# Triangular-inverse levels of the delta-rule mixer: T obtained by transposing U, with a longer side schedule and a new order of mixed tiles for the output projection

A Trainium2 kernel in raw Bass, reviewed for correctness before it was run.

## The reference

~~~python
import jax, jax.numpy as jnp
from jax import lax
import numpy as np
D_MODEL = 2048
BATCH = 1
SEQ = 256
DEPTH = 2
CHUNK = 64
N_EVEN = (DEPTH + 1) // 2
N_ODD = DEPTH // 2
A_HEADS = 8
A_DK = 128
A_DV = 128
A_CONV = 4
B_GROUPS = 8
B_DG = 128
B_BLOCK = 128
A_QK = A_HEADS * A_DK
A_V = A_HEADS * A_DV
B_W = B_GROUPS * B_DG
A_QKV = 2 * A_QK + A_V
IN_COLS = A_QKV + A_V + 2 * A_HEADS + 2 * B_W
MIX_W = A_V + B_W
C_WIDTH = 31
D_FF = 4 * D_MODEL
EPS = 1e-6
kernel_name = "hybrid_deltanet_gmlp_conformer_block"
def rmsnorm(x, g):
    xf = x.astype(jnp.float32)
    y = xf * lax.rsqrt(jnp.mean(xf * xf, axis=-1, keepdims=True) + EPS)
    return (y * g.astype(jnp.float32)).astype(x.dtype)
def layernorm(x, g, b):
    xf = x.astype(jnp.float32)
    mu = jnp.mean(xf, axis=-1, keepdims=True)
    xc = xf - mu
    y = xc * lax.rsqrt(jnp.mean(xc * xc, axis=-1, keepdims=True) + EPS)
    return (y * g.astype(jnp.float32) + b.astype(jnp.float32)).astype(x.dtype)
def l2norm(x):
    return x * lax.rsqrt(jnp.sum(x * x, axis=-1, keepdims=True) + EPS)
def causal_dwconv(x, w):
    k = w.shape[0]
    return lax.conv_general_dilated(
        x, w[:, None, :].astype(x.dtype), window_strides=(1,), padding=[(k - 1, 0)],
        dimension_numbers=("NWC", "WIO", "NWC"), feature_group_count=x.shape[-1])
def gated_delta_rule(q, k, v, g, beta):
    bsz, seq, heads, dk = q.shape
    dv = v.shape[-1]
    n = seq // CHUNK
    def chunks(t):
        return jnp.moveaxis(t.astype(jnp.float32).reshape(bsz, n, CHUNK, heads, -1), 3, 1)
    q = chunks(q) * (dk ** -0.5)
    k = chunks(k)
    v = chunks(v)
    g = jnp.moveaxis(g.astype(jnp.float32).reshape(bsz, n, CHUNK, heads), 3, 1)
    beta = jnp.moveaxis(beta.astype(jnp.float32).reshape(bsz, n, CHUNK, heads), 3, 1)
    g = jnp.cumsum(g, axis=-1)
    tri = jnp.tril(jnp.ones((CHUNK, CHUNK), dtype=bool))
    strict = jnp.tril(jnp.ones((CHUNK, CHUNK), dtype=bool), -1)
    eye = jnp.eye(CHUNK, dtype=jnp.float32)
    decay = jnp.exp(jnp.where(tri, g[..., :, None] - g[..., None, :], -jnp.inf))
    k_beta = k * beta[..., None]
    v_beta = v * beta[..., None]
    a = jnp.einsum("bhnid,bhnjd->bhnij", k_beta, k) * decay
    a = jnp.where(strict, a, 0.0) + eye
    rhs = jnp.concatenate([v_beta, k_beta * jnp.exp(g)[..., None]], axis=-1)
    sol = lax.linalg.triangular_solve(a, rhs, left_side=True, lower=True, unit_diagonal=True)
    u = sol[..., :dv]
    w = sol[..., dv:]
    attn = jnp.einsum("bhnid,bhnjd->bhnij", q, k) * decay
    q_dec = q * jnp.exp(g)[..., None]
    k_tail = k * jnp.exp(g[..., -1:] - g)[..., None]
    g_last = jnp.exp(g[..., -1])
    xs = tuple(jnp.moveaxis(t, 2, 0) for t in (attn, q_dec, k_tail, u, w, g_last))
    def step(state, inp):
        attn_c, qd_c, kt_c, u_c, w_c, gl_c = inp
        v_new = u_c - jnp.einsum("bhck,bhkv->bhcv", w_c, state)
        o_c = (jnp.einsum("bhck,bhkv->bhcv", qd_c, state)
               + jnp.einsum("bhij,bhjv->bhiv", attn_c, v_new))
        state = state * gl_c[..., None, None] + jnp.einsum("bhck,bhcv->bhkv", kt_c, v_new)
        return state, o_c
    s0 = jnp.zeros((bsz, heads, dk, dv), jnp.float32)
    _, o = lax.scan(step, s0, xs)
    return jnp.transpose(o, (1, 0, 3, 2, 4)).reshape(bsz, seq, heads, dv)
def even_mixer(h, w_in, conv_w, a_log, dt_bias, o_norm, ln_g, ln_b, w_s, b_s, w_out):
    bsz, seq, _ = h.shape
    proj = h @ w_in.astype(h.dtype)
    cuts = [int(c) for c in np.cumsum([A_QKV, A_V, A_HEADS, A_HEADS, B_W])]
    qkv, z, b_raw, a_raw, u_raw, v_raw = jnp.split(proj, cuts, axis=-1)
    qkv = jax.nn.silu(causal_dwconv(qkv, conv_w))
    q, k, v = jnp.split(qkv, [A_QK, 2 * A_QK], axis=-1)
    q = l2norm(q.astype(jnp.float32).reshape(bsz, seq, A_HEADS, A_DK))
    k = l2norm(k.astype(jnp.float32).reshape(bsz, seq, A_HEADS, A_DK))
    v = v.reshape(bsz, seq, A_HEADS, A_DV)
    beta = jax.nn.sigmoid(b_raw.astype(jnp.float32))
    g = -jnp.exp(a_log.astype(jnp.float32)) * jax.nn.softplus(
        a_raw.astype(jnp.float32) + dt_bias.astype(jnp.float32))
    o = gated_delta_rule(q, k, v, g, beta)
    o = rmsnorm(o, o_norm) * jax.nn.silu(z.astype(jnp.float32).reshape(bsz, seq, A_HEADS, A_DV))
    out_a = o.reshape(bsz, seq, A_V).astype(h.dtype)
    u = jax.nn.gelu(u_raw, approximate=False)
    vg = jax.nn.gelu(v_raw, approximate=False).reshape(bsz, seq, B_GROUPS, B_DG)
    vg = layernorm(vg, ln_g.reshape(B_GROUPS, B_DG), ln_b.reshape(B_GROUPS, B_DG))
    vg = vg.reshape(bsz, seq // B_BLOCK, B_BLOCK, B_GROUPS, B_DG)
    pos = np.arange(B_BLOCK)
    mask = (pos[None, :] // CHUNK) <= (pos[:, None] // CHUNK)
    w_masked = jnp.where(mask, w_s, 0.0).astype(h.dtype)
    mixed = jnp.einsum("gij,bmjgc->bmigc", w_masked, vg) + b_s.T.astype(h.dtype)[None, None, :, :, None]
    out_b = u * mixed.reshape(bsz, seq, B_W)
    return jnp.concatenate([out_a, out_b], axis=-1) @ w_out.astype(h.dtype)
def conformer_conv(h, pw1, pw1_b, dw, dw_b, ln_g, ln_b, pw2, pw2_b):
    z = h @ pw1.astype(h.dtype) + pw1_b.astype(h.dtype)
    z = z[..., :D_MODEL] * jax.nn.sigmoid(z[..., D_MODEL:])
    z = causal_dwconv(z, dw) + dw_b.astype(h.dtype)
    z = jax.nn.silu(layernorm(z, ln_g, ln_b))
    return z @ pw2.astype(h.dtype) + pw2_b.astype(h.dtype)
def sq_relu_mlp(h, w1, w2):
    a = jax.nn.relu(h @ w1.astype(h.dtype))
    return (a * a) @ w2.astype(h.dtype)
def setup_inputs(seed: int = 0) -> dict:
    key = jax.random.key(seed)
    ks = iter(jax.random.split(key, 40))
    def nrm(shape, scale):
        return jax.random.normal(next(ks), shape, jnp.float32) * scale
    def gain(shape):
        return 1.0 + nrm(shape, 0.05)
    dt = jnp.exp(jax.random.uniform(next(ks), (N_EVEN, A_HEADS), jnp.float32,
                                    np.log(1e-3), np.log(1e-1)))
    return {
        "x": nrm((BATCH, SEQ, D_MODEL), 1.0),
        "e_norm": gain((N_EVEN, D_MODEL)),
        "e_w_in": nrm((N_EVEN, D_MODEL, IN_COLS), D_MODEL ** -0.5),
        "e_conv_w": nrm((N_EVEN, A_CONV, A_QKV), A_CONV ** -0.5),
        "e_a_log": jnp.log(jax.random.uniform(next(ks), (N_EVEN, A_HEADS), jnp.float32, 1.0, 16.0)),
        "e_dt_bias": dt + jnp.log(-jnp.expm1(-dt)),
        "e_o_norm": gain((N_EVEN, A_DV)),
        "e_ln_g": gain((N_EVEN, B_W)),
        "e_ln_b": nrm((N_EVEN, B_W), 0.02),
        "e_w_s": nrm((N_EVEN, B_GROUPS, B_BLOCK, B_BLOCK), B_BLOCK ** -0.5),
        "e_b_s": gain((N_EVEN, B_GROUPS, B_BLOCK)),
        "e_w_out": nrm((N_EVEN, MIX_W, D_MODEL), MIX_W ** -0.5),
        "o_norm": gain((N_ODD, D_MODEL)),
        "o_pw1": nrm((N_ODD, D_MODEL, 2 * D_MODEL), D_MODEL ** -0.5),
        "o_pw1_b": nrm((N_ODD, 2 * D_MODEL), 0.02),
        "o_dw": nrm((N_ODD, C_WIDTH, D_MODEL), C_WIDTH ** -0.5),
        "o_dw_b": nrm((N_ODD, D_MODEL), 0.02),
        "o_ln_g": gain((N_ODD, D_MODEL)),
        "o_ln_b": nrm((N_ODD, D_MODEL), 0.02),
        "o_pw2": nrm((N_ODD, D_MODEL, D_MODEL), D_MODEL ** -0.5),
        "o_pw2_b": nrm((N_ODD, D_MODEL), 0.02),
        "f_norm": gain((DEPTH, D_MODEL)),
        "f_w1": nrm((DEPTH, D_MODEL, D_FF), D_MODEL ** -0.5),
        "f_w2": nrm((DEPTH, D_FF, D_MODEL), D_FF ** -0.5),
        "final_norm": gain((D_MODEL,)),
    }
def reference(x, e_norm, e_w_in, e_conv_w, e_a_log, e_dt_bias, e_o_norm, e_ln_g, e_ln_b,
              e_w_s, e_b_s, e_w_out, o_norm, o_pw1, o_pw1_b, o_dw, o_dw_b, o_ln_g, o_ln_b,
              o_pw2, o_pw2_b, f_norm, f_w1, f_w2, final_norm):
    for layer in range(DEPTH):
        i = layer // 2
        if layer % 2 == 0:
            x = x + even_mixer(rmsnorm(x, e_norm[i]), e_w_in[i], e_conv_w[i], e_a_log[i],
                               e_dt_bias[i], e_o_norm[i], e_ln_g[i], e_ln_b[i], e_w_s[i],
                               e_b_s[i], e_w_out[i])
        else:
            x = x + conformer_conv(rmsnorm(x, o_norm[i]), o_pw1[i], o_pw1_b[i], o_dw[i],
                                   o_dw_b[i], o_ln_g[i], o_ln_b[i], o_pw2[i], o_pw2_b[i])
        x = x + sq_relu_mlp(rmsnorm(x, f_norm[layer]), f_w1[layer], f_w2[layer])
    return rmsnorm(x, final_norm)
_drawn_inputs = setup_inputs
def setup_inputs(seed=0):
    import zlib
    import numpy as np
    out = dict(_drawn_inputs(seed))
    spreads = {}
    factors = {'e_ln_g': 3.197,
     'e_ln_b': 8.0,
     'e_b_s': 2.762,
     'o_norm': 3.056,
     'o_pw1_b': 6.868,
     'o_dw_b': 4.007,
     'o_ln_g': 2.755,
     'o_ln_b': 8.0,
     'o_pw2_b': 5.099,
     'e_o_norm': 4.338}
    for name, (base, spread) in spreads.items():
        noise = np.random.default_rng([zlib.crc32(name.encode()), seed]).standard_normal(out[name].shape)
        drawn = base * np.exp(spread * noise) if base else spread * noise
        out[name] = __import__('jax').numpy.asarray(drawn.astype(out[name].dtype))
    for name, factor in factors.items():
        out[name] = (out[name] * factor).astype(out[name].dtype)
    return out
~~~

## The kernel before

This version passed the check below.

Parts that the change does not touch are left out, as marked.

~~~python
from contextlib import ExitStack
import concourse.bass as bass
from concourse import mybir
from concourse.alu_op_type import AluOpType as ALU
F32 = mybir.dt.float32
F32R = mybir.dt.float32r
ACT = mybir.ActivationFunctionType
AX = mybir.AxisListType.X
P = 128
D = 2048
T = 256
KT = D // P
TT = T // P
H = 8
HH = 4
C = 64
NQ = 4
NB = 16
WD = 31
CH_K = 4
CH_N = 512
CH = CH_K * CH_N
RAW = 2
HALF = CH // 2
SPLIT = 4
G_QKVZ, G_UV, G_WOUT, G_MLP0, G_PW1, G_PW2, G_MLP1, G_END = 0, 8, 12, 16, 48, 56, 60, 92
NEVER = 1 << 30
GATES_START, BLOCK_START, BLOCK_TIME = 32, 59, 33
AT = {"tok": 0, "gb": 8, "feat": 10, "attn": 12, "t_prod": 14, "levels": 15, "w": 27, "v": 28, "s": 29, "o": 31}
UV_ROWS, UV_MIX = 6, 12
NARROW_BANK = [0, 2] * 6 + [0, 4, 6, 4]
UNSPLIT = G_PW2 - G_PW1
WARM = 12
EPS = 1e-6
ACT_TAPS, BLOCK_TAPS, PIVOT_TILE, PIVOT_AT = 24, 8, 8, 5
BLOCKS = ACT_TAPS // BLOCK_TAPS
RING = 4
DVE_TAPS = WD - ACT_TAPS
PRE = 2 * KT
POOLED = 13
OUT_TILES = [(0, 4), (4, 8), (8, 12), (12, 14), (14, 16)]
MIX_ORDER = [0, 1, 2, 3, 8, 9, 10, 11, 12, 13, 4, 5, 6, 7, 14, 15]
QKVZ_AT = [0, 8, 16, 24, 4, 12, 20, 28]
LEVELS = 6
CONSTS = ["ident", "ones", "upto", "fill", "strict", "lev0t"] + [f"lev{i}" for i in range(1, LEVELS + 1)]
PARAMS, _at = {}, 0
for _n, _w in (("e_norm", KT), ("f_norm0", KT), ("o_norm", KT), ("f_norm1", KT), ("final_norm", KT),
               ("pw1_b", 2 * KT), ("dw_b", KT), ("ln_g", KT), ("ln_b", KT), ("pw2_b", KT),
               ("head_norm", 1), ("a_log", H), ("dt_bias", H), ("eps", 1), ("eps_q", 1)):
    PARAMS[_n] = (_at, _at + _w)
    _at += _w
N_PARAMS = _at
def splits_on(G, k):
    if not isinstance(G, int):
        return True
    half = 8 * G + 11 + k
    return half < 8 * G_PW1 or 8 * G_PW2 <= half < 8 * G_END and G >= G_PW2
def build(nc, xt, wts, pw1, w_ba, consts, params, conv_w, dw, rows, w_s, pw_hi, pw_lo, out):
    with ExitStack() as ctx:
        def sb(name, shape, dt=F32):
            return ctx.enter_context(nc.sbuf_tensor(name, shape, dt))
        def sem(name):
            return ctx.enter_context(nc.semaphore(name))
        used = (nc.sbuf_base + 63) // 64 * 64
        sb("arena", [P, 8192 + 4096 + 32])
        xg = nc.alloc_sbuf_tensor_at("xg", [P, KT, 2, T], F32R, offset=used)
        x = nc.alloc_sbuf_tensor_at("x", [P, KT, T], F32, offset=used + 32768)
        x_space = nc.alloc_sbuf_tensor_at("x_space", [P, 8, 512], F32, offset=used + 32768)
        hid_at = (nc.sbuf_base + 63) // 64 * 64
        sb("hid_arena", [P, 8192 + 16])
        hid = nc.alloc_sbuf_tensor_at("hid", [P, KT, 2, T], F32R, offset=hid_at)
        prods = nc.alloc_sbuf_tensor_at("prods", [P, RING, BLOCK_TAPS, T], F32, offset=hid_at)
# ... lines 73 to 97 left out
        ps = ctx.enter_context(nc.psum_tensor("ps", [P, 8, 512], F32))
# ... lines 99 to 108 left out
        zwin = work[:, 2 * KT * T:2 * KT * T + 4 * (T + 32)].rearrange("p (n t) -> p n t", t=T + 32)
        def bank(b):
            return ps[:, b, :].rearrange("p (h c) -> p h c", h=HH)
        def per_head(ap):
# ... lines 113 to 139 left out
        s = {n: sem(n) for n in (
            "wba_hi", "wba_ready", "ba_prod", "ba_cross", "ba_sum", "beta", "softplus", "g", "gc_prod", "gates",
            "qkvz_raw", "qkvz_ready", "uv_ready",
            "tok", "tok_sq", "ss", "root", "normed", "q_decayed", "lg", "gb", "kb_copy", "decay_in", "decay",
            "feat_dve", "feat", "feat_act", "attn", "attn_copy", "inv0", "t_prod",
            "t_copy", "y_prod", "z", "ut_prod", "u_copy",
            "w_prod", "w_copy",
            "v_prod", "v_copy", "s_prod", "state",
# ... lines 148 to 157 left out
        for later, first in (("sq_k", "knT"), ("sq_q", "kbT"), ("C", "kn"), ("U", "qn"), ("T", "kb"), ("Z", "knT"),
                             ("wT", "kbT"), ("v_new", "qnT"), ("o_sq", "decay"), ("o_n", "kd"),
                             ("gate_out", "kt")):
            buf[later] = buf[first]
        ut = x_space[:, 2:4, :]
        u_act, v_act = (acts[:, 2 * i:2 * i + 2, :] for i in range(2))
        v_rows, v_sq = (acts[:, 8 + 2 * i:10 + 2 * i, :].rearrange("p g (m c) -> p (g m) c", m=TT) for i in range(2))
# ... lines 165 to 173 left out
        def twice(ap):
            return ap.unsqueeze(2).to_broadcast([P, 2, TT, P])
        def tok(m):
            return slice(P * m, P * m + P)
        def woven(tokens):
# ... lines 179 to 246 left out
        def _(pool):
            for i in range(4):
                if i == 0:
                    pool.wait_ge(s["tok"], 2)
                else:
                    pool.wait_ge(s["gm_out"], i)
# ... lines 253 to 275 left out
        def _(act):
            side = []
            def copy(dst, src):
                return nc.scalar.activation(dst, src, ACT.Copy)
            def high_part(G, i, skipped=0):
# ... lines 281 to 295 left out
            def copy_cross(G, par, bias=None, skipped=0):
# ... lines 297 to 301 left out
                if bias is None:
                    copy(cross[:], src).then_inc(cross_ready, 1)
                    return
                for t in range(CH_K):
                    ins = nc.scalar.activation(cross[:, t, :], src[:, t, :], ACT.Identity, bias=bias[:, t:t + 1])
                ins.then_inc(cross_ready, 1)
            def norm_part(e, j, xw, between):
# ... lines 309 to 316 left out
                if j is not None:
                    act.wait_ge(xg_raw, e + 1)
                    copy(xg[:, 4 * j:4 * j + 4, 0, :], total[:]).then_inc(xg_hi, 1)
            def root(n, at=7):
                act.wait_ge(ms_ready, n + 1)
# ... lines 322 to 325 left out
            for j in range(4):
                act.wait_ge(xg_raw, j + 1)
                copy(xg[:, 4 * j:4 * j + 4, 0, :], total[:]).then_inc(xg_hi, 1)
                for i in range(2 * j, 2 * j + 2):
                    high_part(0, i)
# ... lines 331 to 337 left out
            act.wait_ge(table_in, 48)
            copy(wba[:, :, 0, :], wba_raw[:]).then_inc(s["wba_hi"], 1)
            split(0, 0)
            root(0)
# ... lines 342 to 350 left out
            def gate_steps():
                yield GATES_START + 1
                act.wait_ge(s["ba_prod"], 1)
                copy(flat_small[:, 0:32].rearrange("p (m c) -> p m c", m=TT),
                     ps[:, 6, 0:128].rearrange("p (m c) -> p m c", m=TT)[:, :, NB:2 * NB]).then_inc(s["ba_cross"], 1)
                nc.scalar.activation(flat_small[:, 128:130], ps[:, 6, 128:130], ACT.Sqrt, scale=1.0 / D,
                                     bias=eps).then_inc(s["ba_cross"], 1)
                yield GATES_START + 5
                act.wait_ge(s["ba_sum"], 1)
                nc.scalar.activation(gates[:, 0], gates[:, 5], ACT.Sigmoid).then_inc(s["beta"], 1)
                nc.scalar.activation(gates[:, 1], gates[:, 6], ACT.Abs).then_inc(act_step, 1)
                yield GATES_START + 7
                act.wait_ge(act_step, 1)
                nc.scalar.activation(flat_small[:, 136:144], param("a_log"), ACT.Exp).then_inc(s["softplus"], 1)
                nc.scalar.activation(gates[:, 2], gates[:, 1], ACT.Exp, scale=-1.0).then_inc(act_step, 1)
                yield GATES_START + 9
                act.wait_ge(act_step, 2)
                nc.scalar.activation(gates[:, 1], gates[:, 2], ACT.Ln, bias=1.0).then_inc(s["softplus"], 1)
                yield GATES_START + 19
                act.wait_ge(s["g"], 2)
                nc.scalar.activation(gates[:, 3], gates[:, 2], ACT.Exp).then_inc(s["gates"], 1)
                nc.scalar.activation(gates[:, 4], gates[:, 4], ACT.Exp).then_inc(s["gates"], 1)
            qkvz(0)
            side = [stream(gate_steps())]
            qkvz(1)
            qkvz(2)
            def mixer_a():
                for b in range(4):
                    hh, m = b // 2, b % 2
                    start = BLOCK_START + BLOCK_TIME * b
                    yield start + AT["tok"]
                    act.wait_ge(s["tok"], b + 1)
                    nc.scalar.activation(buf["sq_k"], bank(4), ACT.Square)
                    nc.scalar.activation(buf["sq_q"], bank(5), ACT.Square).then_inc(s["tok_sq"], 1)
                    yield start + AT["tok"] + 1
                    act.wait_ge(s["ss"], b + 1)
                    nc.scalar.activation(sm(1, 4), sm(0, 4), ACT.Sqrt, bias=eps)
                    nc.scalar.activation(sm(1, 8)[:, 4:8], sm(0, 8)[:, 4:8], ACT.Sqrt, scale=float(P), bias=eps_q).then_inc(s["root"], 1)
                    yield start + AT["gb"]
                    act.wait_ge(s["gb"], b + 1)
                    copy(buf["kbT"], bank(6)).then_inc(s["kb_copy"], 1)
                    act.wait_ge(s["decay_in"], b + 1)
                    nc.scalar.activation(buf["decay"], buf["lg"], ACT.Exp).then_inc(s["decay"], 1)
                    yield start + AT["feat"]
                    act.wait_ge(s["feat"], b + 1)
                    copy(buf["qnT"], bank(4)).then_inc(s["feat_act"], 1)
                    if m:
                        copy(buf["qdT"], bank(5)).then_inc(s["feat_act"], 1)
                    yield start + AT["t_prod"]
                    act.wait_ge(s["t_prod"], b + 1)
                    copy(buf["T"], bank(5)).then_inc(s["t_copy"], 1)
                    for lev in range(1, LEVELS):
                        yield start + AT["levels"] + 2 * lev - 1
                        act.wait_ge(s["ut_prod"], LEVELS * b + lev)
                        copy(ut, ps[:, 4:6, :]).then_inc(s["t_copy"], 1)
                    yield start + AT["levels"] + 2 * LEVELS - 1
                    act.wait_ge(s["ut_prod"], LEVELS * b + LEVELS)
                    copy(buf["U"], bank(4)).then_inc(s["u_copy"], 1)
                    if m:
                        yield start + AT["w"]
                        act.wait_ge(s["w_prod"], hh + 1)
                        nc.scalar.activation(buf["wT"], bank(5), ACT.Copy, scale=-1.0).then_inc(s["w_copy"], 1)
                    yield start + AT["v"]
                    act.wait_ge(s["v_prod"], b + 1)
                    copy(buf["v_new"], bank(6)).then_inc(s["v_copy"], 1)
                    yield start + AT["s"]
                    act.wait_ge(s["s_prod"], b + 1)
                    nc.scalar.activation(buf["o_sq"], bank(4), ACT.Square).then_inc(s["o_sq"], 1)
                    act.wait_ge(s["o_ss"], b + 1)
                    nc.scalar.activation(sm(3, 4), sm(2, 4), ACT.Sqrt, scale=1.0 / P, bias=eps).then_inc(s["o_root"], 1)
                    yield start + AT["o"]
                    act.wait_ge(s["gated"], b + 1)
                    copy(hid[:, 4 * hh:4 * hh + 4, 0, tok(m)], buf["gate_out"]).then_inc(s["mix_hi"], 1)
            def mixer_b():
                for i in range(4):
                    start = 16 * (G_UV + i + 1)
                    yield start + UV_ROWS + 1
                    act.wait_ge(s["gv_center"], i + 1)
                    nc.scalar.activation(v_sq, v_rows, ACT.Square).then_inc(s["gv_sq"], 1)
                    act.wait_ge(s["gv_ss"], i + 1)
                    nc.scalar.activation(sm(6, 4), sm(5, 4), ACT.Sqrt, scale=1.0 / P, bias=eps).then_inc(s["gv_root"], 1)
                    yield start + UV_MIX
                    act.wait_ge(s["gm_out"], i + 1)
                    copy(hid[:, 8 + 2 * i:10 + 2 * i, 0, :], v_act).then_inc(s["gm_hi"], 1)
            side = [stream(mixer_a()), stream(mixer_b())]
            for G in range(3, G_UV):
                qkvz(G)
            for G in range(G_UV, G_WOUT):
# ... lines 439 to 443 left out
                else:
                    act.wait_ge(s["tok"], 2)
                nc.scalar.activation(u_act, total[:, 0:2, :], ACT.Gelu)
                nc.scalar.activation(v_act, total[:, 2:4, :], ACT.Gelu).then_inc(s["uv_ready"], 1)
# ... lines 448 to 452 left out
            for j in range(4):
                G = G_WOUT + j
                split(G, 0, 1)
                if j < 3:
                    x_piece(j + 1)
                norm_part(4 + j, j, x[:, 4 * j:4 * j + 4, :], lambda: split(G, 2))
                split(G, 3, 4, 5, 6, 7)
            side = []
# ... lines 461 to 465 left out
            def pre_high_part(q, j):
# ... lines 467 to 474 left out
                act.wait_ge(pre_hi_out[p], 16 * (4 * q + j // 2 + 1))
                copy(pre_hi[p][:], pre_raw[p][:]).then_inc(pre_high, 1)
            def mlp(base, layer, q, last, last_norm):
                skipped = UNSPLIT * layer
                for j in range(4):
                    G = base + 8 * q + j
# ... lines 481 to 483 left out
                    act.wait_ge(hid_raw, n + 1)
                    copy(hid[:, 4 * j:4 * j + 4, 0, :], padded[:, :, 0:T]).then_inc(hid_hi, 1)
                    split(G, 3, 4, 5, skipped=skipped)
                    if layer == 0:
                        pre_high_part(q, j)
                    split(G, 6, 7, skipped=skipped)
                for j in range(3 if last_norm else 4):
                    G = base + 8 * q + 4 + j
                    copy_cross(G, j % 2, skipped=skipped)
                    split(G, 0, 1, skipped=skipped)
                    if last:
                        e = 8 + 8 * layer + j
                        norm_part(e, None if layer or j > 1 else j, x[:, 4 * j:4 * j + 4, :],
                                  lambda: split(G, 2, skipped=skipped))
                    if last_norm:
                        for t in range(4 * j, 4 * j + 4):
# ... lines 500 to 571 left out
            for j in range(4):
# ... lines 573 to 577 left out
                act.wait_ge(s["ln_act"], j + 1)
                copy(hid[:, 4 * j:4 * j + 4, 0, :], conv[:, 4 * j:4 * j + 4, :]).then_inc(hid_hi, 1)
                if j:
                    for i in range(2 * j + 2, 2 * j + 4):
                        high_part(G_PW2, i, UNSPLIT)
            high_part(G_PW2, 10, UNSPLIT)
            for j in range(4):
                G = G_PW2 + j
                copy_cross(G, G % 2, bias=param("pw2_b")[:, 4 * j:4 * j + 4], skipped=UNSPLIT)
                split(G, 0, 1, skipped=UNSPLIT)
                norm_part(12 + j, j, x[:, 4 * j:4 * j + 4, :], lambda: split(G, 2, skipped=UNSPLIT))
                split(G, 3, 4, 5, 6, 7, skipped=UNSPLIT)
            root(3)
# ... lines 591 to 597 left out
            for n in range(4):
                if n < 3:
                    act.wait_ge(half_free, SPLIT + 8 * (G_END - 1 - UNSPLIT) + 2 * n + 2)
                    copy(cross[:, n, :], ps[:, 4 + n, T:2 * T]).then_inc(s["last_cross"], 1)
                act.wait_ge(s["last_x"], n + 1)
                nc.scalar.activation(padded[:, n, 0:T], x[:, 12 + n, :], ACT.Square).then_inc(s["last_sq"], 1)
# ... lines 604 to 607 left out
        def _(dve):
# ... lines 609 to 631 left out
            def leave_psum(G, par, skipped=0):
# ... lines 633 to 635 left out
                dve.wait_ge(banks_free, G + 3)
            def products(G):
                dve.wait_ge(half_free, SPLIT + 8 * G + 8)
                return in_order(ps[:, NARROW_BANK[G]:NARROW_BANK[G] + 2, :].rearrange("p b (n t) -> p (b n) t", t=T))
# ... lines 640 to 703 left out
            def qkvz(G):
                t0 = QKVZ_AT[G]
                if t0 >= 24:
                    ins = tt(halves(acts[:, t0:t0 + 4, :]), products(G), halves(by_token(rms[:], 4)), ALU.mult)
                    ins.then_inc(banks_free, 1)
                    dve.wait_ge(banks_free, G + 3)
                    split(G, 0, 1, 2, 3, 4, 5, 6, 7)
                    return
                if G:
                    dve.wait_ge(s["qkvz_raw"], G - G // 4)
                tt(halves(padded[:, :, 3:3 + T]), products(G), halves(by_token(rms[:], 4)), ALU.mult).then_inc(banks_free, 1)
                dve.wait_ge(banks_free, G + 3)
                for k in range(4):
# ... lines 717 to 729 left out
            def gate_steps():
                yield GATES_START + 3
                dve.wait_ge(s["ba_cross"], 2)
                ba = ps[:, 6, 0:128].rearrange("p (m c) -> p m c", m=TT)[:, :, 0:NB]
# ... lines 734 to 741 left out
                ins.then_inc(s["ba_sum"], 1)
                yield GATES_START + 11
                dve.wait_ge(s["softplus"], 2)
                link(stt(gates[:, 1], gates[:, 6], 0.0, gates[:, 1], ALU.max, ALU.add))
                stt(gates[:, 1], gates[:, 1], -1.0, flat_small[:, 136:144].unsqueeze(1).to_broadcast([P, TT, H]),
                    ALU.mult, ALU.mult).then_inc(s["g"], 1)
                yield GATES_START + 17
                dve.wait_ge(s["gc_prod"], 1)
                link(nc.vector.tensor_copy(gates[:, 2], ps[:, 6, 0:16].rearrange("p (m h) -> p m h", m=TT)))
# ... lines 751 to 756 left out
            def mixer_a():
                for b in range(4):
                    hh, m = b // 2, b % 2
                    start = BLOCK_START + BLOCK_TIME * b
                    heads = slice(HH * hh, HH * hh + HH)
                    beta, g, gc, eg, et = (gates[:, i, m, heads] for i in range(5))
# ... lines 763 to 765 left out
                    tt(buf["lg"], all_heads(const("upto")), per_head(g), ALU.mult).then_inc(s["lg"], 1)
                    yield start + AT["tok"]
                    dve.wait_ge(s["tok_sq"], b + 1)
                    nc.vector.tensor_reduce(sm(0, 4), buf["sq_k"], AX, ALU.add)
                    nc.vector.tensor_reduce(sm(0, 8)[:, 4:8], buf["sq_q"], AX, ALU.add).then_inc(s["ss"], 1)
                    tt(buf["vb"], bank(6), per_head(beta), ALU.mult)
                    yield start + AT["tok"] + 2
                    dve.wait_ge(s["root"], b + 1)
                    link(nc.vector.reciprocal(sm(4), sm(1)))
                    tt(buf["kn"], bank(4), per_head(sm(4, 4)), ALU.mult)
                    link(tt(buf["qn"], bank(5), per_head(sm(4, 8)[:, 4:8]), ALU.mult))
                    tt(buf["kb"], buf["kn"], per_head(beta), ALU.mult).then_inc(s["normed"], 1)
                    yield start + AT["tok"] + 3
                    if m:
                        tt(buf["qd"], buf["qn"], per_head(eg), ALU.mult).then_inc(s["q_decayed"], 1)
                    else:
                        tt(buf["kt"], buf["kn"], per_head(et), ALU.mult)
                    yield start + AT["gb"]
                    dve.wait_ge(s["gb"], b + 1)
                    link(tt(buf["lg"], bank(4), per_head(gc), ALU.subtract))
                    tt(buf["lg"], buf["lg"], all_heads(const("fill")), ALU.min).then_inc(s["decay_in"], 1)
                    nc.vector.tensor_copy(buf["knT"], bank(5)).then_inc(s["feat_dve"], 1)
                    if m:
                        dve.wait_ge(s["normed"], b + 1)
                        tt(buf["kd"], buf["kb"], per_head(eg), ALU.mult)
                    yield start + AT["feat"]
                    dve.wait_ge(s["decay"], b + 1)
                    link(tt(buf["decay_s"], buf["decay"], all_heads(const("strict")), ALU.mult))
                    dve.wait_ge(s["feat"], b + 1)
                    link(tt(buf["C"], bank(6), buf["decay_s"], ALU.mult))
                    link(tt(buf["C"], buf["C"], all_heads(const("ident")), ALU.add))
                    tt(buf["U"], buf["C"], all_heads(const("lev0t")), ALU.mult).then_inc(s["inv0"], 1)
                    yield start + AT["attn"]
                    dve.wait_ge(s["attn"], b + 1)
                    tt(buf["attnT"], bank(4), buf["decay"], ALU.mult).then_inc(s["attn_copy"], 1)
                    for lev in range(1, LEVELS + 1):
                        yield start + AT["levels"] + 2 * lev - 2
                        dve.wait_ge(s["y_prod"], LEVELS * b + lev)
                        tt(buf["Z"], bank(6), all_heads(const(f"lev{lev}")), ALU.mult).then_inc(s["z"], 1)
                    yield start + AT["s"]
                    if m == 0:
                        dve.wait_ge(s["s_prod"], b + 1)
                        nc.vector.tensor_copy(buf["state"], bank(5)).then_inc(s["state"], 1)
                    dve.wait_ge(s["o_sq"], b + 1)
                    nc.vector.tensor_reduce(sm(2, 4), buf["o_sq"], AX, ALU.add).then_inc(s["o_ss"], 1)
                    dve.wait_ge(s["o_root"], b + 1)
                    link(nc.vector.reciprocal(sm(7, 4), sm(3, 4)))
                    tt(buf["o_n"], bank(4), per_head(sm(7, 4)), ALU.mult).then_inc(s["o_norm"], 1)
                    yield start + AT["o"]
                    dve.wait_ge(s["o_prod"], b + 1)
                    z0 = 24 + HH * hh
                    dve.wait_ge(s["qkvz_ready"], 4 * hh + 4)
                    stt(buf["gate_out"], bank(6), param("head_norm"), acts[:, z0:z0 + HH, tok(m)], ALU.mult,
                        ALU.mult).then_inc(s["gated"], 1)
                    dve.wait_ge(s["mix_hi"], b + 1)
                    dst = hid[:, HH * hh:HH * hh + HH, :, tok(m)]
                    tt(dst[:, :, 1, :], buf["gate_out"], dst[:, :, 0, :].bitcast(F32), ALU.subtract).then_inc(s["mix_a"], 1)
                    dve.wait_ge(s["mix_a"], b + 1)
            def mixer_b():
                by_row = lambda ap: ap.unsqueeze(2).to_broadcast([P, 2 * TT, P])
                four = lambda ap: ap.rearrange("p (g m) c -> p g m c", m=TT)
                for i in range(4):
                    start = 16 * (G_UV + i + 1)
                    yield start + UV_ROWS
                    dve.wait_ge(s["gv_prod"], i + 1)
                    link(nc.vector.tensor_reduce(sm(8, 4), bank(7), AX, ALU.add))
                    link(nc.vector.tensor_scalar(sm(8, 4), sm(8, 4), 1.0 / P, None, ALU.mult))
                    tt(v_rows, bank(7), by_row(sm(8, 4)), ALU.subtract).then_inc(s["gv_center"], 1)
                    yield start + UV_ROWS + 1
                    dve.wait_ge(rows_in, 64 * (i + 1))
# ... lines 836 to 846 left out
                    mixed = v_act.rearrange("p g (m c) -> p g m c", m=TT)
                    link(tt(mixed, four(bank(7)), twice(b_s2), ALU.add))
                    tt(v_act, v_act, u_act, ALU.mult).then_inc(s["gm_out"], 1)
                    dve.wait_ge(s["gm_hi"], i + 1)
# ... lines 851 to 855 left out
            for G in range(G_UV, G_WOUT):
                if G > G_UV:
                    dve.wait_ge(s["uv_ready"], G - G_UV)
                tt(halves(total[:]), products(G), halves(by_token(rms[:], 4)), ALU.mult).then_inc(banks_free, 1)
                dve.wait_ge(banks_free, G + 3)
                split(G, 0, 1, 2, 3, 4, 5, 6, 7)
            dve.wait_ge(s["uv_ready"], 4)
            for j in range(4):
                G = G_WOUT + j
                dve.wait_ge(x_again[j], 16)
                w = x[:, 4 * j:4 * j + 4, :]
                tt(halves(w), halves(w), products(G), ALU.add).then_inc(banks_free, 1)
                dve.wait_ge(banks_free, G + 3)
                split(G, 0, 1)
# ... lines 870 to 887 left out
            def mlp(base, layer, q, last, gain):
                skipped = UNSPLIT * layer
                for j in range(4):
                    G = base + 8 * q + j
# ... lines 892 to 907 left out
                for j in range(3 if last and layer else 4):
                    G = base + 8 * q + 4 + j
# ... lines 910 to 1050 left out
        def _(pe):
# ... lines 1052 to 1164 left out
            def gate_products():
                yield 19
                mean_squares(0)
                for kt in range(KT):
# ... lines 1169 to 1171 left out
                    for m in range(TT):
                        mm(ps[:, 6, 64 * m:64 * m + 2 * NB], xg[:, kt, 0, tok(m)],
                           wba[:, kt].rearrange("p a b -> p (a b)"), start=(kt == 0 and m == 0), stop=False,
                           skip_group_check=True)
                        mm(ps[:, 6, 64 * m + NB:64 * m + 2 * NB], xg[:, kt, 1, tok(m)], wba[:, kt, 0, :], start=False,
                           stop=(kt == KT - 1), skip_group_check=True)
            narrow_group(0, xg, xg_tiles)
# ... lines 1179 to 1181 left out
            for m in range(TT):
                ins = mm(ps[:, 6, 128 + m:129 + m], ssum[:, tok(m)], const("ones")[:, 0:1], start=True, stop=True)
            ins.then_inc(s["ba_prod"], 1)
            def decay_products():
                yield GATES_START + 14
                pe.wait_ge(s["g"], 1)
                mm(ps[:, 6, 0:16], const("upto"), gates[:, 1].rearrange("p m h -> p (m h)"), start=True, stop=True)
# ... lines 1189 to 1192 left out
            def transposes(b, src):
                for h in range(HH):
                    ins = nc.tensor.transpose(bank(b)[:, h, :], src(h), const("ident"))
                return ins
            def products(b, left, right):
                for h in range(HH):
                    ins = mm(bank(b)[:, h, :], left[:, h, :], right[:, h, :], start=True, stop=True)
                return ins
            def sums(b, left, right, step):
                for h in range(HH):
                    ins = mm(bank(b)[:, h, :], left[:, h, :], right[:, h, :], start=(step == 0 and h == 0),
                             stop=(step == 1), skip_group_check=True)
                return ins
            def mixer_a():
                for b in range(4):
                    hh, m = b // 2, b % 2
                    start = BLOCK_START + BLOCK_TIME * b
                    yield start + AT["tok"]
                    pe.wait_ge(s["qkvz_ready"], 4 * hh + 3)
                    if b:
                        pe.wait_ge(s["gated"], b)
                        pe.wait_ge(s["state"], (b + 1) // 2)
                    else:
                        pe.wait_ge(s["g"], 2)
                    transposes(4, lambda h: acts[:, 8 + HH * hh + h, tok(m)])
                    transposes(5, lambda h: acts[:, HH * hh + h, tok(m)])
                    transposes(6, lambda h: acts[:, 16 + HH * hh + h, tok(m)]).then_inc(s["tok"], 1)
                    yield start + AT["gb"]
                    pe.wait_ge(s["normed"], b + 1)
                    mm(ps[:, 4, :], const("ones"), buf["lg"].rearrange("p h c -> p (h c)"), start=True, stop=True)
                    transposes(5, lambda h: buf["kn"][:, h, :])
                    transposes(6, lambda h: buf["kb"][:, h, :]).then_inc(s["gb"], 1)
                    yield start + AT["feat"]
                    pe.wait_ge(s["feat_dve"], b + 1)
                    pe.wait_ge(s["kb_copy"], b + 1)
                    transposes(4, lambda h: buf["qn"][:, h, :])
                    if m:
                        transposes(5, lambda h: buf["qd"][:, h, :])
                    products(6, buf["knT"], buf["kbT"]).then_inc(s["feat"], 1)
                    yield start + AT["attn"]
                    pe.wait_ge(s["feat_act"], 3 * hh + 2 * m + 1)
                    products(4, buf["knT"], buf["qnT"]).then_inc(s["attn"], 1)
                    yield start + AT["t_prod"]
                    pe.wait_ge(s["inv0"], b + 1)
                    transposes(5, lambda h: buf["U"][:, h, :]).then_inc(s["t_prod"], 1)
                    for lev in range(1, LEVELS + 1):
                        yield start + AT["levels"] + 2 * lev - 2
                        pe.wait_ge(s["t_copy"], LEVELS * b + lev)
                        products(6, buf["C"], buf["T"]).then_inc(s["y_prod"], 1)
                        yield start + AT["levels"] + 2 * lev - 1
                        pe.wait_ge(s["z"], LEVELS * b + lev)
                        if lev == 1:
                            pe.wait_ge(s["attn_copy"], b + 1)
                        ins = products(4, buf["Z"], buf["U"])
                        if lev < LEVELS:
                            ins = products(5, buf["U"], buf["Z"])
                        ins.then_inc(s["ut_prod"], 1)
                    yield start + AT["w"]
                    pe.wait_ge(s["u_copy"], b + 1)
                    if m:
                        products(5, buf["kd"], buf["U"]).then_inc(s["w_prod"], 1)
                        pe.wait_ge(s["state"], hh + 1)
                        sums(6, buf["U"], buf["vb"], 0)
                        sums(4, buf["qdT"], buf["state"], 0)
                        yield start + AT["v"]
                        pe.wait_ge(s["w_copy"], hh + 1)
                        sums(6, buf["wT"], buf["state"], 1).then_inc(s["v_prod"], 1)
                    else:
                        products(6, buf["U"], buf["vb"]).then_inc(s["v_prod"], 1)
                    yield start + AT["s"]
                    pe.wait_ge(s["v_copy"], b + 1)
                    if m:
                        ins = sums(4, buf["attnT"], buf["v_new"], 1)
                    else:
                        products(4, buf["attnT"], buf["v_new"])
                        ins = products(5, buf["kt"], buf["v_new"])
                    ins.then_inc(s["s_prod"], 1)
                    yield start + AT["o"]
                    pe.wait_ge(s["o_norm"], b + 1)
                    transposes(6, lambda h: buf["o_n"][:, h, :]).then_inc(s["o_prod"], 1)
            def mixer_b():
                for i in range(4):
                    start = 16 * (G_UV + i + 1)
                    yield start + UV_ROWS
                    pe.wait_ge(s["uv_ready"], i + 1)
                    if i:
                        pe.wait_ge(s["gm_out"], i)
                    else:
                        pe.wait_ge(root_ready, 1)
                    for g in range(2):
                        for m in range(TT):
                            ins = nc.tensor.transpose(bank(7)[:, TT * g + m, :], v_act[:, g, tok(m)], const("ident"))
                    ins.then_inc(s["gv_prod"], 1)
                    yield start + UV_MIX
                    pe.wait_ge(s["gv_norm"], i + 1)
                    for g in range(2):
                        for m in range(TT):
                            ins = mm(bank(7)[:, TT * g + m, :], v_rows[:, TT * g + m, :], w_s2[:, g, :], start=True,
                                     stop=True)
                    ins.then_inc(s["mixed"], 1)
            side = [stream(mixer_a()), stream(mixer_b())]
            for G in range(3, G_WOUT):
                narrow_group(G, xg, lambda i: None)
            def mixed_tiles(i):
                tile = MIX_ORDER[2 * i]
                if tile < 8:
                    pe.wait_ge(s["mix_a"], 2 + 2 * (tile // 4))
                else:
                    pe.wait_ge(s["mix_b"], tile // 2 - 3)
            for G in range(G_WOUT, G_MLP0):
                narrow_group(G, hid, mixed_tiles, MIX_ORDER)
            def mlp(base, layer):
                skipped, fours = UNSPLIT * layer, 4 * layer
# ... lines 1306 to 1358 left out
_INS = ["xt", "wts", "pw1", "w_ba", "consts", "params", "conv_w", "dw", "rows", "w_s"]
def tables():
# ... lines 1361 to 1363 left out
    t = {"ident": np.eye(P), "ones": np.ones((P, P)), "upto": upto,
         "fill": np.where(upto, 3e38, -3e38), "strict": upto & (i[:, None] < i[None, :])}
    for lev in range(LEVELS + 1):
        size = 1 << lev
        below = (i[:, None] // (2 * size) == i[None, :] // (2 * size)) & (i[:, None] // size > i[None, :] // size)
        m = np.eye(P) - below
        t["lev0t" if lev == 0 else f"lev{lev}"] = m.T if lev == 0 else m
    return np.ascontiguousarray(np.stack([t[n] for n in CONSTS], 1).astype(np.float32))
def kernel(**inputs):
# ... lines 1373 to 1388 left out
    for i in range(4):
        cols += [u[:, 256 * i:256 * i + 256], vr[:, 256 * i:256 * i + 256]]
    parts = [chunks(np.concatenate(cols, 1)), chunks(a["e_w_out"][0].reshape(KT, P, D)[MIX_ORDER].reshape(D, D))]
    def mlp(layer):
        for i in range(NQ):
# ... lines 1394 to 1402 left out
    parts[-1][-4:] = w.reshape(KT, P, 4, P).transpose(2, 1, 0, 3).reshape(4, P, CH)
    wide = lambda v: np.broadcast_to(v[None, :], (P, v.size))
    params = {"e_norm": tiles(a["e_norm"][0]), "f_norm0": tiles(a["f_norm"][0]), "o_norm": tiles(a["o_norm"][0]),
              "f_norm1": tiles(a["f_norm"][1]), "final_norm": tiles(a["final_norm"]), "pw1_b": tiles(a["o_pw1_b"][0]),
# ... lines 1407 to 1424 left out
    args = [nc.dram_tensor(f"in_{n}", arrays[n].shape, F32, kind="ExternalInput").ap() for n in _INS]
    out = nc.dram_tensor("out_t", (P, KT, T), F32, kind="ExternalOutput").ap()
    scratch = [nc.dram_tensor(f"pw_{n}", (PRE, P, HALF), F32, kind="Internal").ap() for n in ("hi", "lo")]
# ... lines 1428 to 1431 left out
~~~

## The change

Each doubling level but the last used to form both U and T by products and copy the two banks together. Now a level forms only U and ScalarE copies it out; at every level but the last, TensorE then transposes it into bank 5 and ScalarE copies that as T, which replaces one product per head by a transpose. A level therefore takes three schedule slots instead of two, so `AT` and `BLOCK_TIME` grow. `MIX_ORDER` puts tiles 4 to 7, which now finish latest, at the end of the output projection's contraction, and the host packs `e_w_out` with the same list.

~~~diff
--- before.py
+++ after.py
@@ -24,10 +24,10 @@
 HALF = CH // 2
 SPLIT = 4
 G_QKVZ, G_UV, G_WOUT, G_MLP0, G_PW1, G_PW2, G_MLP1, G_END = 0, 8, 12, 16, 48, 56, 60, 92
 NEVER = 1 << 30
-GATES_START, BLOCK_START, BLOCK_TIME = 32, 59, 33
-AT = {"tok": 0, "gb": 8, "feat": 10, "attn": 12, "t_prod": 14, "levels": 15, "w": 27, "v": 28, "s": 29, "o": 31}
+GATES_START, BLOCK_START, BLOCK_TIME = 32, 59, 38
+AT = {"tok": 0, "gb": 8, "feat": 10, "attn": 12, "t_prod": 14, "levels": 15, "w": 32, "v": 33, "s": 34, "o": 36}
 UV_ROWS, UV_MIX = 6, 12
 NARROW_BANK = [0, 2] * 6 + [0, 4, 6, 4]
 UNSPLIT = G_PW2 - G_PW1
 WARM = 12
@@ -38,9 +38,9 @@
 DVE_TAPS = WD - ACT_TAPS
 PRE = 2 * KT
 POOLED = 13
 OUT_TILES = [(0, 4), (4, 8), (8, 12), (12, 14), (14, 16)]
-MIX_ORDER = [0, 1, 2, 3, 8, 9, 10, 11, 12, 13, 4, 5, 6, 7, 14, 15]
+MIX_ORDER = [0, 1, 2, 3, 8, 9, 10, 11, 12, 13, 14, 15, 4, 5, 6, 7]
 QKVZ_AT = [0, 8, 16, 24, 4, 12, 20, 28]
 LEVELS = 6
 CONSTS = ["ident", "ones", "upto", "fill", "strict", "lev0t"] + [f"lev{i}" for i in range(1, LEVELS + 1)]
 PARAMS, _at = {}, 0
@@ -396,17 +396,18 @@
                     copy(buf["qnT"], bank(4)).then_inc(s["feat_act"], 1)
                     if m:
                         copy(buf["qdT"], bank(5)).then_inc(s["feat_act"], 1)
                     yield start + AT["t_prod"]
-                    act.wait_ge(s["t_prod"], b + 1)
+                    act.wait_ge(s["t_prod"], LEVELS * b + 1)
                     copy(buf["T"], bank(5)).then_inc(s["t_copy"], 1)
-                    for lev in range(1, LEVELS):
-                        yield start + AT["levels"] + 2 * lev - 1
+                    for lev in range(1, LEVELS + 1):
+                        yield start + AT["levels"] + 3 * lev - 2
                         act.wait_ge(s["ut_prod"], LEVELS * b + lev)
-                        copy(ut, ps[:, 4:6, :]).then_inc(s["t_copy"], 1)
-                    yield start + AT["levels"] + 2 * LEVELS - 1
-                    act.wait_ge(s["ut_prod"], LEVELS * b + LEVELS)
-                    copy(buf["U"], bank(4)).then_inc(s["u_copy"], 1)
+                        copy(buf["U"], bank(4)).then_inc(s["u_copy"], 1)
+                        if lev < LEVELS:
+                            yield start + AT["levels"] + 3 * lev - 1
+                            act.wait_ge(s["t_prod"], LEVELS * b + lev + 1)
+                            copy(buf["T"], bank(5)).then_inc(s["t_copy"], 1)
                     if m:
                         yield start + AT["w"]
                         act.wait_ge(s["w_prod"], hh + 1)
                         nc.scalar.activation(buf["wT"], bank(5), ACT.Copy, scale=-1.0).then_inc(s["w_copy"], 1)
@@ -798,9 +799,9 @@
                     yield start + AT["attn"]
                     dve.wait_ge(s["attn"], b + 1)
                     tt(buf["attnT"], bank(4), buf["decay"], ALU.mult).then_inc(s["attn_copy"], 1)
                     for lev in range(1, LEVELS + 1):
-                        yield start + AT["levels"] + 2 * lev - 2
+                        yield start + AT["levels"] + 3 * lev - 3
                         dve.wait_ge(s["y_prod"], LEVELS * b + lev)
                         tt(buf["Z"], bank(6), all_heads(const(f"lev{lev}")), ALU.mult).then_inc(s["z"], 1)
                     yield start + AT["s"]
                     if m == 0:
@@ -1235,21 +1236,22 @@
                     yield start + AT["t_prod"]
                     pe.wait_ge(s["inv0"], b + 1)
                     transposes(5, lambda h: buf["U"][:, h, :]).then_inc(s["t_prod"], 1)
                     for lev in range(1, LEVELS + 1):
-                        yield start + AT["levels"] + 2 * lev - 2
+                        yield start + AT["levels"] + 3 * lev - 3
                         pe.wait_ge(s["t_copy"], LEVELS * b + lev)
                         products(6, buf["C"], buf["T"]).then_inc(s["y_prod"], 1)
-                        yield start + AT["levels"] + 2 * lev - 1
+                        yield start + AT["levels"] + 3 * lev - 2
                         pe.wait_ge(s["z"], LEVELS * b + lev)
                         if lev == 1:
                             pe.wait_ge(s["attn_copy"], b + 1)
-                        ins = products(4, buf["Z"], buf["U"])
+                        products(4, buf["Z"], buf["U"]).then_inc(s["ut_prod"], 1)
                         if lev < LEVELS:
-                            ins = products(5, buf["U"], buf["Z"])
-                        ins.then_inc(s["ut_prod"], 1)
+                            yield start + AT["levels"] + 3 * lev - 1
+                            pe.wait_ge(s["u_copy"], LEVELS * b + lev)
+                            transposes(5, lambda h: buf["U"][:, h, :]).then_inc(s["t_prod"], 1)
                     yield start + AT["w"]
-                    pe.wait_ge(s["u_copy"], b + 1)
+                    pe.wait_ge(s["u_copy"], LEVELS * (b + 1))
                     if m:
                         products(5, buf["kd"], buf["U"]).then_inc(s["w_prod"], 1)
                         pe.wait_ge(s["state"], hh + 1)
                         sums(6, buf["U"], buf["vb"], 0)
~~~

## The check

The check is the build for the chip, then a run in the instruction-level simulator with its race detector on. The run must end, and the outputs must be finite and agree with the reference within bounds. The ways it can end:

A. it passes
B. a data race: two accesses to the same memory (SBUF, PSUM or DRAM) that nothing orders, a PSUM bank conflict among them
C. a semaphore race: a wait that different increments can meet, or an increment or clear that is not ordered with a wait and can change what the wait sees
D. deadlock or hang: instructions wait on each other for ever, whether the build finds the cycle, the simulator stops, or the run times out
E. NaN or inf turns up in an output or on the way
F. wrong values: finite, but they differ from the reference by more than the check allows
G. a read of memory that was never written or still holds another tile's data, or an access out of bounds
H. the build refuses the kernel: no space, an operand or instruction that the hardware rules do not allow, or a check of the builder such as low-precision accumulation
I. the chip stops the program with an error

## The review, before the run

**Semaphore counts in the levels**
- `t_prod` gets one increment from the first transpose and five in the levels, so six per block. ScalarE waits for `LEVELS * b + 1` and `LEVELS * b + lev + 1` for lev 1..5, which matches.
- `t_copy` gets 1 + 5 = 6 per block. TensorE waits for `LEVELS * b + lev` up to 6.
- `ut_prod` and `u_copy` get six per block, and the waits run to `LEVELS * (b + 1)`. No shown wait keeps the old one-per-block count of `u_copy`.

**Banks and buffers in the levels**
- Bank 4: `products(4, Z, U)` of a level follows the `u_copy` wait of the level before. At lev 1 it follows `attn_copy`.
- Bank 5: the transpose at lev follows the wait on `t_copy` `LEVELS * b + lev`, so T's last read of the bank is over.
- Bank 6: the next Y follows the `z` wait in TensorE order.
- U is overwritten only after `ut_prod`, and T only after a `t_prod` that comes later in TensorE order than the product reading T. Z is rewritten after a `y_prod` that follows its reader.

**Numerics.** T is the exact transpose of U, so the recurrence is unchanged. The weight rows use the same `MIX_ORDER`, so layout and contraction agree.

**Schedule (least trusted)**
Side steps are emitted in static program order by their time label. The labels run 16 to a group:
- `start = 16 * (G_UV + i + 1)` places mixer_b's use of a UV group in TensorE's next group.
- ScalarE and VectorE handle group G during labels 16(G+1) onward.

The tick code is left out, but the gate and UV labels fit this reading.

Group `G_WOUT` = 12 covers labels 192..207 on TensorE, and half i sits near 192 + 2i. `mixed_tiles(i)` blocks on `MIX_ORDER[2 * i]`.

*Tile 14.*
- In the old order it sat at i = 7, near 206. The last UV mix has label 192 + `UV_MIX` = 204 and was emitted just before that.
- In the new order `MIX_ORDER[10]` is 14, so i = 5 (near 202) waits for `mix_b` >= 14 // 2 - 3 = 4.
- The fourth `mix_b` follows from the fourth `mixed`, which TensorE itself emits at 204. The wait stands in front of its own cause. `UV_MIX` was not moved.

*Tiles 4 to 7.*
- The last block used to start at 59 + 99 = 158 and end at 189, well before 192. It now starts at 59 + 114 = 173.
- Its late steps fall at w 205, v 206, s 207 and o 209.
- At i = 6 (near 204) the wait is `mix_a` >= 4. That count needs `gated` 4, hence `o_prod` 4, which TensorE emits at 209 in group 13. Moving these tiles to the end of the group gains too few slots.

*VectorE.* It makes the same circle. Label 209 falls after `products(G)` for G = 12, which waits for TensorE to finish group 12. TensorE in turn needs VectorE's fourth `mix_a`.

An escape needs TensorE's ticks to run about five labels ahead. An offset of seven or more would break the UV steps: label 150 waits for `uv_ready` of a group that ends at 143. Only a narrow, unnatural offset fits.

**Banks and `x_space` at the tail.** Group 13 uses bank 4 (`NARROW_BANK[13]`), and the x reload reuses `x_space`. Group 13 comes only after group 12's wait for `mix_a` >= 4, and the x reload waits for the same count, which the last block raises at its end. So neither should race, and TensorE should be blocked earlier.

**Earlier blocks.** Blocks 0 to 2 end at 95, 133 and 171. Their `qkvz_ready` needs (3, 4, 7, 8) are met by groups handled before those labels.

**Chances:** A 8%, B 4%, C 1%, D 84%, E 0.5%, F 1%, G 0.5%, H 0.5%, I 0.5%.

Forecast: D.

## The result

The version deadlocked.

~~~text
DeadlockException: Deadlock detected!
simulate(): machine quiescent with 54 timeline(s) still parked — deadlock:
  core 0 I-1024: parked on SemWait { wait: SyncWait { sync_type: semaphore, id: 187, ant_name: Some("t_prod"), wait_mode: sem_ge_imm, wait_value: Some(24), wait_reg: None }, receive_overhead_ns: 8 }
  core 0 I-1026: parked on DeviceAcquire { device: Engine { engine: Activation, component: WAIT_STAGE }, role: OTHER, parts: DeviceParts { mask: 65535, mode: 0 } }
  core 0 I-16368: parked on SemWait { wait: SyncWait { sync_type: semaphore, id: 117, ant_name: Some("lo_ready"), wait_mode: sem_ge_reg, wait_value: None, wait_reg: Some("SP_tmp_108") }, receive_overhead_ns: 0 }
  core 0 I-16511: parked on DeviceAcquire { device: Engine { engine: Pool, component: WAIT_STAGE }, role: OTHER, parts: DeviceParts { mask: 65535, mode: 0 } }
  core 0 I-350: parked on SemWait { wait: SyncWait { sync_type: semaphore, id: 224, ant_name: Some("conv"), wait_mode: sem_ge_imm, wait_value: Some(2), wait_reg: None }, receive_overhead_ns: 35 }
  core 0 I-351: parked on DeviceAcquire { device: Engine { engine: Pool, component: WAIT_STAGE }, role: OTHER, parts: DeviceParts { mask: 65535, mode: 0 } }
  core 0 I-353: parked on DeviceAcquire { device: Engine { engine: Pool, component: WAIT_STAGE }, role: OTHER, parts: DeviceParts { mask: 65535, mode: 0 } }
  core 0 I-4610: parked on SemWait { wait: SyncWait { sync_type: semaphore, id: 189, ant_name: Some("y_prod"), wait_mode: sem_ge_imm, wait_value: Some(24), wait_reg: None }, receive_overhead_ns: 7 }
  core 0 I-4612: parked on DeviceAcquire { device: Engine { engine: DVE, component: WAIT_STAGE }, role: OTHER, parts: DeviceParts { mask: 65535, mode: 0 } }
  core 0 I-4614: parked on DeviceAcquire { device: Engine { engine: DVE, component: WAIT_STAGE }, role: OTHER, parts: DeviceParts { mask: 65535, mode: 0 } }
  core 0 I-4616: parked on DeviceAcquire { device: Engine { engine: DVE, component: WAIT_STAGE }, role: OTHER, parts: DeviceParts { mask: 65535, mode: 0 } }
  core 0 I-4618: parked on DeviceAcquire { device: Engine { engine: DVE, component: WAIT_STAGE }, role: OTHER, parts: DeviceParts { mask: 65535, mode: 0 } }
  core 0 I-4620: parked on DeviceAcquire { device: Engine { engine: DVE, component: WAIT_STAGE }, role: OTHER, parts: DeviceParts { mask: 65535, mode: 0 } }
  core 0 I-4622: parked on DeviceAcquire { device: Engine { engine: DVE, component: WAIT_STAGE }, role: OTHER, parts: DeviceParts { mask: 65535, mode: 0 } }
[cut]
~~~

## The repair

A later version passed the same check. Against the failing version:

~~~diff
--- before.py
+++ after.py
@@ -19,33 +19,33 @@
 WD = 31
 CH_K = 4
 CH_N = 512
 CH = CH_K * CH_N
 RAW = 2
 HALF = CH // 2
 SPLIT = 4
 G_QKVZ, G_UV, G_WOUT, G_MLP0, G_PW1, G_PW2, G_MLP1, G_END = 0, 8, 12, 16, 48, 56, 60, 92
 NEVER = 1 << 30
-GATES_START, BLOCK_START, BLOCK_TIME = 32, 59, 38
-AT = {"tok": 0, "gb": 8, "feat": 10, "attn": 12, "t_prod": 14, "levels": 15, "w": 32, "v": 33, "s": 34, "o": 36}
+GATES_START, BLOCK_START, BLOCK_TIME = 32, 59, 36
+AT = {"tok": 0, "gb": 7, "feat": 9, "attn": 11, "t_prod": 12, "levels": 13, "w": 30, "v": 31, "s": 32, "o": 34}
 UV_ROWS, UV_MIX = 6, 12
 NARROW_BANK = [0, 2] * 6 + [0, 4, 6, 4]
 UNSPLIT = G_PW2 - G_PW1
 WARM = 12
 EPS = 1e-6
 ACT_TAPS, BLOCK_TAPS, PIVOT_TILE, PIVOT_AT = 24, 8, 8, 5
 BLOCKS = ACT_TAPS // BLOCK_TAPS
 RING = 4
 DVE_TAPS = WD - ACT_TAPS
 PRE = 2 * KT
 POOLED = 13
 OUT_TILES = [(0, 4), (4, 8), (8, 12), (12, 14), (14, 16)]
-MIX_ORDER = [0, 1, 2, 3, 8, 9, 10, 11, 12, 13, 14, 15, 4, 5, 6, 7]
+MIX_ORDER = [0, 1, 2, 3, 8, 9, 10, 11, 12, 13, 4, 5, 6, 7, 14, 15]
 QKVZ_AT = [0, 8, 16, 24, 4, 12, 20, 28]
 LEVELS = 6
 CONSTS = ["ident", "ones", "upto", "fill", "strict", "lev0t"] + [f"lev{i}" for i in range(1, LEVELS + 1)]
 PARAMS, _at = {}, 0
 for _n, _w in (("e_norm", KT), ("f_norm0", KT), ("o_norm", KT), ("f_norm1", KT), ("final_norm", KT),
                ("pw1_b", 2 * KT), ("dw_b", KT), ("ln_g", KT), ("ln_b", KT), ("pw2_b", KT),
                ("head_norm", 1), ("a_log", H), ("dt_bias", H), ("eps", 1), ("eps_q", 1)):
     PARAMS[_n] = (_at, _at + _w)
     _at += _w
~~~

## Which parts matter

Each of these was run through the same check:

- only the part of the repair at lines 28 to 29 (from `GATES_START, BLOCK_START, BLOCK_TIME = 32, 59, 38`) of the failing version: deadlocked, as before
- only the part of the repair at lines 42 to 42 (from `MIX_ORDER = [0, 1, 2, 3, 8, 9, 10, 11, 12, 13, 14, 15, 4, 5, 6, 7]`) of the failing version: deadlocked, as before

## Why

**How far each engine got**

ScalarE is parked on `t_prod` at 24. Its wait is `act.wait_ge(s["t_prod"], LEVELS * b + lev + 1)`, and 24 = 6 * 3 + 5 + 1, so this is block 3, level 5. To reach it, ScalarE had already passed `ut_prod` at 23 and issued U's copy of level 5.

VectorE is parked on `y_prod` at 24 = 6 * 3 + 6, which is level 6 of the same block.

Both are owed by TensorE. Block 3 starts at 59 + 3 * 38 = 173 and its levels at 188. On TensorE:
- The level 5 product that raises `ut_prod` to 23 has label 188 + 15 - 2 = 201.
- The transpose that raises `t_prod` to 24 has label 188 + 15 - 1 = 202.
- The level 6 `y_prod` has label 203.

So TensorE ran the step at 201 and never ran the step at 202.

**What stands between 201 and 202**

At 16 labels to a group and two to a call of `mixed_tiles`, group `G_WOUT` = 12 begins at 192, and its call i = 5 falls at 202. With the changed list, `MIX_ORDER[10]` is 14, so that call waits for `mix_b` >= 14 // 2 - 3 = 4.

The fourth `mix_b` needs the fourth `mixed`, which TensorE raises in mixer_b at 16 * (8 + 3 + 1) + `UV_MIX` = 204. In source, mixer_b is written above `mixed_tiles`. In TensorE's emitted stream the wait near 202 comes first and its cause, at 204, comes after it.

TensorE therefore waits for its own later instruction. ScalarE and VectorE then wait for TensorE steps at 202 and 203, behind the same wait.

**A second cycle behind the first**

The last block's transposes that raise `o_prod` have label 173 + 36 = 209. Tiles 4 to 7 need `mix_a` >= 4, which needs that step. They are asked for at i = 6, near 204. This run stops before it gets there.

**The repair**

Both parts are needed, as the runs show.
- With the schedule lines alone, the run still deadlocks. Tile 14 is still asked for at i = 5, ahead of the mix at 204.
- With `MIX_ORDER` alone, the run still deadlocks. Tile 14 moves back to i = 7, near 206, after 204. But tile 4 is then at i = 5 and needs `mix_a` 4, while the last block's `o` is still at 209.
- With both, block 3 starts at 59 + 3 * 36 = 167 and its `o` falls at 167 + 34 = 201, one label ahead of i = 5. Tile 14 stays after 204.

This is a cure: by these labels both causes now precede their waits in TensorE's stream. The margin for tile 4 is one label. `BLOCK_TIME` = 36 with the failing version's `o` of 36 would give 203, and `BLOCK_TIME` = 38 with `o` = 34 would give 207. Both are too late by the same arithmetic, not run.

The rewritten level protocol (U's copy, then the transpose, with counts of six per block) stays unchanged in the repaired version. Its counts and banks are not the fault. It contributes only by taking three labels per level, which pushed the last block later.

**Not settled**

TensorE's own parked line is cut off, and `narrow_group` and the tick code are left out. The mapping of i = 5 to label 202 is inferred, though the stop between 201 and 202 fits it exactly. The single-part runs give only the verdict, so where they stopped is arithmetic.

## On a chip

A chip would hang as well: TensorE would wait on a semaphore that only a later matmul of its own stream can lead to. The Trainium skill's TensorE page says matmuls start and complete in program order and only weight loads are pulled ahead, and its page on debugging hangs lists unsatisfiable waits as a cause of hangs.

## The review in hindsight

The review was right, and the step that decided it was to give both sides of one wait a label in TensorE's emitted order: "i = 5 (near 202) waits for `mix_b` >= 14 // 2 - 3 = 4", against a fourth `mixed` "which TensorE itself emits at 204". The message fits to within one label: the step at 201 ran and the one at 202 did not.

It also named the second cycle, over `mix_a` and the last block's `o` at 209. The run with only `MIX_ORDER` restored still deadlocked, which agrees with that. The 16 labels to a group were inferred from the gate and UV labels, and the review said so.

Clearing the level counts and banks was right too, since the repaired version keeps them. No real flaw.

## What to carry to other kernels

Where side work is woven into an engine's stream by time labels, a change to step length or to consumption order can put a wait ahead of its cause even when every semaphore count is right. For each wait in the main stream, work out its label and that of the last step on the same engine that the awaited value depends on, and require the step to come first. Do this for every producer chain in the reordered list: here moving one set of tiles later brought another forward, and fixing either chain alone still deadlocked.
